# A change to a kernel

A Trainium2 kernel in raw Bass. Each change is traced through the code before it is run; then its result is given, and at the end why.

## The inputs

From the reference program:

~~~python
D_MODEL = 1024
BATCH = 1
SEQ = 512
DEPTH = 2
D_BRANCH = 512
M_HEADS = 4
M_HEAD_DIM = D_BRANCH // M_HEADS
M_CHUNK = 64
M_CONV = 4
R_BLOCKS = 8
R_BLOCK_DIM = D_BRANCH // R_BLOCKS
R_CONV = 4
R_C = 8.0
A_HEADS = 8
A_HEAD_DIM = D_BRANCH // A_HEADS
IDX_HEADS = 8
IDX_DIM = 64
TOPK_MAX = 256
Q_BLOCK = 128
ROPE_THETA = 10000.0
D_FF = 3 * D_MODEL
FFN_CONV = 3
EPS = 1e-6
IN_SPLITS = (
    2 * D_BRANCH,
    D_BRANCH,
    D_BRANCH,
    M_HEADS,
    M_HEADS,
    D_BRANCH,
    D_BRANCH,
    D_BRANCH,
    D_BRANCH,
    D_BRANCH,
    IDX_HEADS * IDX_DIM,
    IDX_DIM,
    IDX_HEADS,
    3 * D_MODEL,
)
N_IN = sum(IN_SPLITS)
CHUNK = 64
D_RWKV = D_MODEL // 2
HEAD_SIZE = 64
N_HEADS = D_RWKV // HEAD_SIZE
D_DECAY_LORA = max(32, int(round(1.8 * D_MODEL ** 0.5 / 32)) * 32)
D_AAA_LORA = max(32, int(round(1.8 * D_MODEL ** 0.5 / 32)) * 32)
D_MV_LORA = max(32, int(round(0.7 * D_MODEL ** 0.5 / 32)) * 32)
D_POOL = D_MODEL // 2
N_MOD = 6 * D_MODEL
def setup_inputs(seed=0):
    out = dict(first_inputs(seed))
    for name, value in second_inputs(seed + 1).items():
        if name != "x":
            out[name + "_2"] = value
    return out
def setup_inputs(seed=0):
    import zlib
    import numpy as np
    out = dict(_drawn_inputs(seed))
    spreads = {}
    factors = {'mlstm_conv_b': 5.5,
     'mlstm_i_bias': 64.0,
     'mlstm_norm': 5.305,
     'rglru_b_a': 44.713,
     'rglru_b_x': 23.775,
     'ffn_conv_b': 3.239,
     'norm_final': 2.729,
     'v_down_2': 2.987,
     'mu_v_2': 7.021,
     'w_up_2': 8.0,
     'a0_2': 8.0,
     'v0_2': 64.0,
     'v_up_2': 2.956,
     'k_k_2': 15.22,
     'k_a_2': 4.192,
     'lnx_g_2': 10.987,
     'lnx_b_2': 60.595,
     'pool_scale_2': 9.388,
     'norm_ffn': 4.118,
     'norm2_g_2': 3.491}
    for name, (base, spread) in spreads.items():
        noise = np.random.default_rng([zlib.crc32(name.encode()), seed]).standard_normal(out[name].shape)
        drawn = base * np.exp(spread * noise) if base else spread * noise
        out[name] = __import__('jax').numpy.asarray(drawn.astype(out[name].dtype))
    for name, factor in factors.items():
        out[name] = (out[name] * factor).astype(out[name].dtype)
    return out
~~~

## The kernel

This version passes the check below. Parts that the changes do not touch are left out, as marked.

~~~python
import math
from collections import namedtuple
from contextlib import ExitStack, contextmanager
import numpy as np
import concourse.bass as bass
from concourse import mybir
FP32 = mybir.dt.float32
FP32R = mybir.dt.float32r
ALU = mybir.AluOpType
ACT = mybir.ActivationFunctionType
AX = mybir.AxisListType
P = 128
D = 1024
S = 512
DEPTH = 2
KD = D // P
ST = S // P
# ... lines 18 to 31 left out
CH = 64
NCH = S // CH
NP = 4
# ... lines 35 to 43 left out
    cols = {}
# ... lines 45 to 71 left out
class Core:
# ... lines 73 to 79 left out
    def sem(self, name):
        if name not in self.sems:
            if name not in self.idle and self.made < self.MOST:
                self.idle[name] = self.ctx.enter_context(self.nc.semaphore(name))
                self.made += 1
            self.sems[name] = self.idle.pop(name if name in self.idle else next(iter(self.idle)))
        if name not in self.used and not name.startswith(self.LASTING):
            self.used.append(name)
        return self.sems[name]
    @contextmanager
    def stage(self):
# ... lines 91 to 93 left out
        first = [n for n in nums if n - 1 not in nums]
        last = [n for n in nums if n + 1 not in nums]
# ... lines 96 to 108 left out
        self.core = core
# ... lines 110 to 177 left out
        after = self.sections[at + len(names):at + len(names) + 1] if more else []
# ... lines 179 to 193 left out
class Kernel:
    SQ, NTMP, RSTD, ROWS = 17, 12, 14, 27
    def __init__(self, tag, other=None, nc=None, ctx=None, const_dram=None):
# ... lines 197 to 204 left out
        self.core = core = Core(nc, ctx)
# ... lines 206 to 210 left out
        self.cols = core.sb("param_cols", [P, 2, P])
        self.small = core.sb("small", [P, 300])
        flat = core.sb("arena", [P, 52 * S + 16])
        self.arena = flat[:, 0:52 * S].rearrange("p (a n) -> p a n", n=S)
# ... lines 215 to 218 left out
        self.ps = ctx.enter_context(nc.psum_tensor("banks", [P, 8, S], FP32))
# ... lines 220 to 226 left out
    def c(self, name):
        a, b = CONST_COLS[name]
        return self.const[:, a:b]
    def col(self, name, j=0):
# ... lines 231 to 238 left out
    def params(self, bank=5):
        nc, core, ps = self.nc, self.core, self.ps
        zero, came, turned, cols_ok = (core.sem(self.tag + "rows_zero"), core.sem(self.tag + "param_in"),
# ... lines 242 to 258 left out
        def dve_part(dve):
            dve.wait_ge(turned, 1)
# ... lines 261 to 308 left out
        sem = self.core.sem
# ... lines 310 to 323 left out
    def six_dve(self, dve, n, j):
        def add(to, other):
            self.nc.vector.tensor_tensor(self.sq(to), self.sq(to), self.sq(other), ALU.add).then_inc(n.pair, 1)
# ... lines 327 to 337 left out
    def sum_columns(self, pe, n, sq, cols, first, last):
# ... lines 339 to 341 left out
        for t in range(ST):
            ins = self.nc.tensor.matmul(self.ps[:, 4 + t, 0:w], sq[:, t * P:t * P + P], cols,
# ... lines 344 to 347 left out
    def spread_pe(self, pe, n, rstd, bank, wait=True):
        if wait:
            pe.wait_ge(n.rstd, 1)
        for t in range(ST):
            ins = self.nc.tensor.matmul(self.ps[:, bank, t * P:t * P + P], rstd[:, t:t + 1].to_broadcast([P, P]),
                                        self.c("ident"), start=True, stop=True)
        ins.then_inc(n.spread, 1)
# ... lines 355 to 433 left out
    def merge(self, srcs, gate, acc_at, prod_at, out, first_bank=None, last_gates=None):
        nc, core, ring, ps, A = self.nc, self.core, self.ring, self.ps, self.arena
        u = self.u0["branch"]
        sem = core.sem
# ... lines 438 to 444 left out
        def act_part(act):
            for b in range(n_br):
# ... lines 447 to 449 left out
                if b or not first_made:
                    nc.scalar.activation(dst, self.tiles(srcs[b], 4), ACT.Copy).then_inc(y_hi, 1)
# ... lines 452 to 486 left out
        def dve_part(dve):
            def lo_of(b):
                dve.wait_ge(y_hi, b + 1 - first_made)
                hl = slice(4 * (b % 2), 4 * (b % 2) + 4)
                nc.vector.tensor_tensor(self.lo[:, hl, :], self.tiles(srcs[b], 4),
                                        self.hi[:, hl, :].bitcast(FP32), ALU.subtract).then_inc(y_lo, 1)
# ... lines 493 to 526 left out
class Outer:
    def __init__(self, k, tag, name, pairs, source, base=0, gate=None, first=2, cut=False):
        self.cut, self.tag = cut, tag
        self.k, self.pairs, self.source, self.base, self.gate, self.first = k, pairs, source, base, gate, first
# ... lines 531 to 545 left out
    def hi(self, act, i, s):
        self.k.nc.scalar.activation(self.k.hi[:, self.at(i, s), :], self.source(i, s), ACT.Copy).then_inc(self.hi_ok, 1)
    def lo(self, dve, i, s):
        k = self.k
        dve.wait_ge(self.hi_ok, i * 2 + (s + 1))
        k.nc.vector.tensor_tensor(k.lo[:, self.at(i, s), :], self.source(i, s), k.hi[:, self.at(i, s), :].bitcast(FP32),
                                  ALU.subtract).then_inc(self.lo_ok, 1)
    def slot_pe(self, pe, i, s, first):
# ... lines 554 to 559 left out
        for kk in range(width):
            op = self.base + 2 * s + kk
            for m in range(KD):
# ... lines 563 to 565 left out
                ins = three_pass(k.nc, k.ps[:, m, :], (wh[:, kk, cols], wl[:, kk, cols]),
                                 (k.hi[:, op, :], k.lo[:, op, :]), first and kk == 0, False)
                if kk == 0 and m == 0:
                    ins.then_inc(ring.tile[s], 1)
                elif kk == width - 1 and m == KD - 1:
                    ins.then_inc(ring.done[s], 1)
    def last_pe(self, pe, between):
# ... lines 573 to 577 left out
        for n, m in enumerate(self.order):
            cols = slice(m * P, m * P + P)
            for kk in (0, 1):
                op = self.base + 2 * s + kk
                ins = three_pass(k.nc, k.ps[:, m, :], (wh[:, kk, cols], wl[:, kk, cols]),
                                 (k.hi[:, op, :], k.lo[:, op, :]), False, kk == 1)
                if n == 0 and kk == 0:
                    ins.then_inc(ring.tile[s], 1)
                elif n == KD - 1 and kk == 1:
                    ins.then_inc(ring.done[s], 1)
                elif kk == 1:
                    ins.then_inc(self.tile_ok, 1)
            between(n)
    def early(self):
        last = self.pairs - 1
# ... lines 593 to 691 left out
    def norm_twice(self, nxt):
        k, n, last_u = self.k, self.n, self.u0 + self.pairs
        ps, nc = k.ps, k.nc
# ... lines 695 to 735 left out
        def final_x(dve):
            dve.wait_ge(n.spread, 2)
            for m in range(KD):
                g = nxt.col("first_gain", m)
                ins = nc.vector.scalar_tensor_tensor(k.x[:, m, :], k.x[:, m, :], g, ps[:, 5, :], ALU.mult, ALU.mult)
            ins.then_inc(k.core.sem("x_final"), 1)
# ... lines 742 to 744 left out
class First(Kernel):
    AQ, AK, AV, QI, KI, SC, YB, T = 0, 4, 8, 12, 16, 17, 21, 25
# ... lines 747 to 819 left out
    def top_rounds(self, dve, qt, r0, r1):
        A, w, best = self.arena, (qt + 1) * P, self.small[:, 0:8]
        total = A[:, self.SC + qt, 0:w]
        left = A[:, self.SC, 2 * P:2 * P + w] if qt == 1 else A[:, self.AV + 2, 0:w]
# ... lines 824 to 831 left out
    def branch_inputs(self, n, rope_dram, small_dram, before, after=None, raw=None):
        nc, core, ring, ps, A = self.nc, self.core, self.ring, self.ps, self.arena
        u, sem, pad = self.u0, core.sem, self.pad
        i_bias, f_bias, w_a, w_x = small_dram
        cos, sin = A[:, 46, :], A[:, 47, :]
        turned = [A[:, self.T, :], A[:, self.T + 1, :]]
# ... lines 838 to 853 left out
        LT = [A[:, self.QI + 1 + i, :] for i in range(3)]
# ... lines 855 to 859 left out
        table_in, turn_ok, turn_used = sem("table_in"), sem("turned"), sem("turned_used")
# ... lines 861 to 1043 left out
        def rope_act(act, i, u_, b):
            self.wait_tile(act, u_, b)
            act.wait_ge(turn_used, i)
            for q in range(4):
                ins = nc.scalar.activation(turned[b % 2][32 * q:32 * q + 32, :],
                                           ps[32 * swapped(q):32 * swapped(q) + 32, b, :], ACT.Copy)
            ins.then_inc(turn_ok, 1)
# ... lines 1051 to 1059 left out
        def pad_act(act, i, u_, b):
# ... lines 1061 to 1063 left out
            nc.scalar.activation(pad[b % 2][:, 3:3 + S], ps[:, b, :], ACT.Copy).then_inc(ring.bank_free[b], 1)
# ... lines 1065 to 1074 left out
        def lru_gates_act(act, j):
# ... lines 1076 to 1080 left out
            for m, name in ((0, "lru_ba"), (1, "lru_bx")):
                for q in (0, 1):
                    r = slice(64 * q, 64 * q + 64)
                    ins = nc.scalar.activation(LT[m][r, :], ps[64 * m:64 * m + 64, 4 + q, :], ACT.Sigmoid,
                                               bias=self.col(name, j)[r, :])
                ins.then_inc(rl_ok, 1)
# ... lines 1087 to 1096 left out
        def act_part(act):
# ... lines 1098 to 1100 left out
            for q in range(4):
                ins = nc.scalar.activation(turned[1][32 * q:32 * q + 32, :],
                                           ps[32 * swapped(q):32 * swapped(q) + 32, 1, :], ACT.Copy)
            ins.then_inc(turn_ok, 1)
# ... lines 1105 to 1147 left out
            for b in range(4):
                self.wait_tile(act, u["mv"], 3)
                nc.scalar.activation(self.values[:, b, :, 0:P], ps[:, b, :].rearrange("p (h d) -> p h d", h=4),
                                     ACT.Copy).then_inc(ring.bank_free[b], 1)
# ... lines 1152 to 1195 left out
            for h in (0, 1):
# ... lines 1197 to 1201 left out
                nc.scalar.activation(A[:, self.YA + h, :], ps[:, turn_bank[h], :], ACT.Copy,
                                     scale=self.col("mlstm_norm", h)).then_inc(yt_used, 1)
            for b in range(4):
                self.wait_tile(act, u["av"], 3)
                nc.scalar.activation(A[:, self.AV + b, :], ps[:, b, :], ACT.Copy).then_inc(ring.bank_free[b], 1)
        tt_, ts_, stt_ = nc.vector.tensor_tensor, nc.vector.tensor_scalar, nc.vector.scalar_tensor_tensor
        def rope_dve(dve, i, dst, b):
# ... lines 1209 to 1212 left out
            tt_(dst, dst, turned[b % 2], ALU.add).then_inc(turn_used, 1)
# ... lines 1214 to 1253 left out
        def conv_dve(dve, i, b, w, j, dst, taps, jw):
# ... lines 1255 to 1257 left out
            for t in range(1, taps):
                dve.drain()
                ins = stt_(dst, src[:, t:t + S], self.col(w + "_w", jw + t * self.conv_tiles[w]), dst,
                           ALU.mult, ALU.add)
            ins.then_inc(conv_ok, 1)
        def gap_dve(dve, h):
# ... lines 1264 to 1266 left out
            for j in range(ST):
                e = prob[:, off[j]:off[j] + S - j * P]
                ts_(e, ps[:, 7, j * P:S], am[:, j, h:h + 1], 0.0, ALU.subtract, ALU.max).then_inc(gap, 1)
# ... lines 1270 to 1278 left out
        def value_dve(dve, h):
            head = lambda v: v[:, 4 * h:4 * h + 4]
            blocks = lambda v: v.rearrange("p (t d) -> p t d", t=ST)
            wide = lambda v: head(v).unsqueeze(2).to_broadcast([P, ST, P])
# ... lines 1283 to 1294 left out
            tt_(y, value_at[:, :, 0:P], wide(rcp), ALU.mult).then_inc(pv_used, 1)
# ... lines 1296 to 1300 left out
            tt_(y, y, wide(stat), ALU.add).then_inc(cent, 1)
# ... lines 1302 to 1468 left out
    def gates_attention(self):
        nc, core, ring, ps, A = self.nc, self.core, self.ring, self.ps, self.arena
        u = self.u0["gates"]
        sem = core.sem
        att, biased, negmax, p_sum, p_t, pt_ok, pt_used, y_ps, y_ok, yt, yt_ok = (
            sem("att"), sem("att_biased"), sem("neg_max"), sem("probs"), sem("probs_t"), sem("probs_t_ok"),
            sem("pv_done"), sem("y_ps"), sem("y_tm"), sem("y_t"), sem("y_t_used"))
# ... lines 1476 to 1479 left out
        SC = 64 ** -0.5
# ... lines 1481 to 1568 left out
        def att_act(act, n0):
            qt = order[n0]
            n = (qt + 1) * P
            for h in range(A_HEADS):
# ... lines 1573 to 1579 left out
                nc.scalar.activation(prob_t[c % 2][:, 0:n], ps[:, 5, 0:n], ACT.Copy).then_inc(pt_ok, 1)
# ... lines 1581 to 1619 left out
        def att_dve(dve, n0):
# ... lines 1621 to 1640 left out
            nc.vector.tensor_tensor(A[:, self.SC + qt, :].rearrange("p (h d) -> p h d", h=A_HEADS),
                                    ps[:, 6, :].rearrange("p (h d) -> p h d", h=A_HEADS),
                                    tot.unsqueeze(2).to_broadcast([P, A_HEADS, 64]), ALU.mult).then_inc(y_ok, 1)
# ... lines 1644 to 1674 left out
    def ffn_up(self, n, ada, mod_at, params, down):
        adav = ada.rearrange("(k p) n -> p k n", p=P)
        ada_w, acc, turned = self.tiles(0, KD), self.arena[:, 20, :], self.arena[:, 9, :]
# ... lines 1678 to 1682 left out
        nc, core, ring, ps, A = self.nc, self.core, self.ring, self.ps, self.arena
        u = self.u0["up"]
        sem = core.sem
# ... lines 1686 to 1691 left out
        LAST = 11
# ... lines 1693 to 1700 left out
                        last = nc.tensor.matmul(ps[32 * r:32 * r + 32, 4, 0:48], self.c("ident2")[:, 32 * g:32 * g + 32],
                                                columns[:, r, :], start=(g == 0), stop=(g == 1))
# ... lines 1703 to 1708 left out
        def act_part(act):
            act.wait_ge(pad_zero, 1)
            def turn(i):
                act.wait_ge(ada_used, i + 1)
                act.dma_start(ada_w, adav[:, :, bass.ds(i * 512, 512)]).then_inc(ada_in, 16)
                for t in (0, 1):
                    self.wait_tile(act, i + u, t)
                    nc.scalar.activation(pad[t][:, 3:3 + S], ps[:, t, :], ACT.Copy)\
                        .then_inc(ring.bank_free[t], 1)
                    act.drain().then_inc(pad_ok, 1)
                self.schedule.hi(act, i + (u + 1), 0)
                for t in (0, 1):
                    act.wait_ge(conv_ok, i * 2 + (t + 1))
                    nc.scalar.activation(g[t], g[t], ACT.Gelu_apprx_tanh).then_inc(gelu_ok, 1)
# ... lines 1723 to 1730 left out
        def dve_part(dve):
# ... lines 1732 to 1734 left out
            def conv(i):
                for t in (0, 1):
# ... lines 1737 to 1741 left out
                    for k in (1, 2):
                        dve.drain()
                        ins = nc.vector.scalar_tensor_tensor(g[t], pad[t][:, 1 + k:1 + k + S], w[k], g[t],
                                                             ALU.mult, ALU.add)
                    ins.then_inc(conv_ok, 1)
            def condition(i):
                dve.wait_ge(ada_in, i * 16 + 16)
                nc.vector.tensor_scalar(acc, ada_w[:, 0, :], c_act[:, 0:1], None, ALU.mult)
                for k in range(1, KD):
                    dve.drain()
                    ins = nc.vector.scalar_tensor_tensor(acc, ada_w[:, k, :], c_act[:, k:k + 1], acc,
                                                         ALU.mult, ALU.add)
                ins.then_inc(ada_used, 1)
# ... lines 1755 to 1772 left out
            condition(LAST).then_inc(mod_sums, 1)
# ... lines 1774 to 1784 left out
        def bank_ready(pe, m):
            if m < 4:
                pe.wait_ge(ring.bank_free[m], u + LAST + 1)
# ... lines 1788 to 1794 left out
        A = self.arena
# ... lines 1796 to 1852 left out
class Second(Kernel):
    R, K, V, B, KK, G, GG, YB = 0, 4, 8, 12, 16, 20, 24, 28
# ... lines 1855 to 1857 left out
    KB_TM, V_TM, BB_TM = 40, 32, 44
# ... lines 1859 to 1874 left out
    def sections(self, w_in, v_down, proj_a, proj_b, w_out, gu, down):
# ... lines 1876 to 1880 left out
        def columns(v, first, other=SLOT, step=512):
# ... lines 1882 to 1894 left out
        half = lambda b: b[:, 0:1024]
# ... lines 1896 to 1927 left out
    def inputs(self, n, pool_w, lora_w, x_final, final_x=None):
        nc, core, ring, ps, A = self.nc, self.core, self.ring, self.ps, self.arena
        u = self.u0
        sem = core.sem
# ... lines 1932 to 1934 left out
        wide = A[:, 42:44, :].rearrange("p a n -> p (a n)")[:, 0:S + 16]
# ... lines 1936 to 1941 left out
        W = 16
        mu_buf, mu_row, _ = self.param_at["mu"]
        def shift_act(act, n, u_, b):
            self.wait_tile(act, u_, b)
            act.wait_ge(shift_ok, n)
            nc.scalar.activation(pad[b % 2][:, W:W + S], ps[:, b, :], ACT.Copy).then_inc(ring.bank_free[b], 1)
# ... lines 1948 to 1955 left out
        def pool_out(act, g):
            act.wait_ge(pool_prod, g + 1)
            nc.scalar.activation(A[:, self.YB + g, :], ps[:, 4 + g, :], ACT.Copy,
                                 scale=self.col("pool_scale", g)).then_inc(pool_read, 1)
# ... lines 1960 to 2002 left out
        def pool_step(act, g):
# ... lines 2004 to 2007 left out
            nc.scalar.activation(pad[0][:, W:W + S], ps[:, g, :], ACT.Copy).then_inc(ring.bank_free[g], 1)
# ... lines 2009 to 2092 left out
    def prepare(self, v_first):
        nc, core, ring, ps, A = self.nc, self.core, self.ring, self.ps, self.arena
        u = self.u0["gates_b"]
        sem = core.sem
# ... lines 2097 to 2103 left out
        t_ok, t_used = sem("tm_turned"), sem("tm_used")
        WUA, GU0, GUV = (A[:, self.LW + j, :] for j in range(3))
        L0, L1, L2 = (A[:, self.LORA + j, :] for j in range(3))
        T = [A[:, self.TMP + j, :] for j in range(4)]
# ... lines 2108 to 2133 left out
        def pe_part(pe):
# ... lines 2135 to 2165 left out
            for n, (src, _, g) in enumerate(jobs):
                if n == 0:
                    pe.wait_ge(gg, 4)
                elif n == 1 and self.l:
                    pe.wait_ge(vv, 4)
                elif n == 2:
                    pe.wait_ge(root, 4)
                elif n == 3:
                    pe.wait_ge(bv_ok, 4)
                elif n == 4:
# ... lines 2176 to 2179 left out
                for cc in (0, 1):
                    for pr in range(NP):
                        for h in (0, 1):
                            q = self.halves(h)
                            col = (cc * NP + pr) * CH
                            tok = (2 * g + cc) * CH
                            last = nc.tensor.matmul(ps[q, turn_bank[n % 4], col:col + CH], A[q, src + pr, tok:tok + CH],
                                                    self.c("ident")[q, q], start=True, stop=True)
                last.then_inc(t_ok, 1)
# ... lines 2189 to 2196 left out
        def act_part(act):
            for j in range(4):
# ... lines 2199 to 2201 left out
                nc.scalar.activation(T[0], ps[:, 4, :], ACT.Sigmoid, bias=self.col("w0", j)).then_inc(dec, 1)
                nc.scalar.activation(A[:, self.B + j, :], ps[:, 5, :], ACT.Sigmoid, bias=self.col("a0", j))\
                    .then_inc(aa, 1)
                if self.l:
                    act.wait_ge(lora_v, j + 1)
                    nc.scalar.activation(T[1], ps[:, 7, :], ACT.Sigmoid, bias=self.col("v0", j)).then_inc(vv, 1)
                nc.scalar.activation(A[:, self.GG + j, :], ps[:, 6, :], ACT.Copy).then_inc(gg, 1)
# ... lines 2209 to 2224 left out
            for n, (_, dst, g) in enumerate(jobs):
                act.wait_ge(t_ok, n + 1)
                nc.scalar.activation(A[:, dst + g, :], ps[:, turn_bank[n % 4], :], ACT.Copy,
# ... lines 2228 to 2230 left out
        def dve_part(dve):
# ... lines 2232 to 2235 left out
            for j in range(4):
                r, kx, v, b, kk, g, vf = (A[:, x + j, :] for x in (self.R, self.K, self.V, self.B, self.KK,
                                                                   self.G, self.VF))
                ts_(kk, kx, self.col("k_k", j), None, ALU.mult)
# ... lines 2240 to 2245 left out
                if self.l:
                    tt_(X0, vf, v, ALU.subtract)
# ... lines 2248 to 2254 left out
                ts_(X0, b, 1.0, self.col("k_a", j), ALU.subtract, ALU.mult)
# ... lines 2256 to 2258 left out
                stt_(T[3], r, self.col("r_k", j), kx, ALU.mult, ALU.mult).then_inc(rk_ok, 1)
# ... lines 2260 to 2274 left out
                k3, e3 = (y.rearrange("p (c t) -> p c t", t=CH) for y in (kk, T[0]))
                tt_(k3[:, :, 1:CH], k3[:, :, 1:CH], e3[:, :, 0:CH - 1], ALU.mult)
                tt_(kx, kx, T[1], ALU.mult)
                tt_(b, b, T[1], ALU.mult)
                nc.vector.tensor_copy(egl[:, 8 * j:8 * j + 8].unsqueeze(2), e3[:, :, CH - 1:CH])
# ... lines 2280 to 2284 left out
                self.schedule.lo(dve, u + 3, s)
        return Parts(sp_part, pe_part, act_part, dve_part)
    def halves(self, h):
        return slice(64 * h, 64 * h + 64)
    def scan(self):
        nc, core, ps, A = self.nc, self.core, self.ps, self.arena
        sem = core.sem
        AT, W = A[:, 48, :], A[:, 49, :]
# ... lines 2293 to 2309 stand in the diff
                                                            sem("scan_y_read"))
        wide = lambda m: m.unsqueeze(1).to_broadcast([P, 8, CH])
        as3 = lambda v: v.rearrange("p (u n) -> p u n", n=CH)
        LEVELS = (2, 4, 8, 16, 32)
        cols = lambda cc, pr: slice((cc * NP + pr) * CH, (cc * NP + pr) * CH + CH)
        quarter = lambda pr: slice(pr * CH, pr * CH + CH)
        upper = lambda pr: slice(256 + pr * CH, 256 + pr * CH + CH)
        LAST = len(LEVELS) - 1
        def pe_part(pe):
            def key_products(g, cc, pr, bank, left):
                tok = slice((2 * g + cc) * CH, (2 * g + cc) * CH + CH)
                for h in (0, 1):
                    q = self.halves(h)
                    out = ps[q, bank + cc, :].rearrange("p (a n) -> p a n", a=2)[:, :, quarter(pr)]
                    last = nc.tensor.matmul(out, A[q, left + pr, tok], A[q, self.R + pr:self.KK + pr + 1:self.KK, tok],
                                            start=True, stop=True)
                return last
            def start_products(g):
                for cc in (0, 1):
                    for pr in range(NP):
                        last = key_products(g, cc, pr, 0, self.B)
                last.then_inc(start_ps, 1)
            def outer_products(g):
                for cc in (0, 1):
                    for pr in range(NP):
                        last = key_products(g, cc, pr, 2, self.K)
                last.then_inc(outer_ps, 1)
            def output(g, cc, pr):
                tok = slice((2 * g + cc) * CH, (2 * g + cc) * CH + CH)
                for h in (0, 1):
# ... lines 2340 to 2354 stand in the diff
                pe.wait_ge(r_ok, 2 * g + cc + 1)
# ... lines 2356 to 2365 stand in the diff
                    q, col = self.halves(h), cols(cc, pr)
# ... lines 2367 to 2401 stand in the diff
                pe.wait_ge(s_ok, 2 * g + 1)
                for pr in range(NP):
                    last = right_side(g, 0, pr)
                last.then_inc(r_ps, 1)
            for b in range(4):
                pe.wait_ge(self.ring.bank_free[b], self.u0["gates_a"] + 1)
            start_products(0)
            outer_products(0)
            pe.wait_ge(sem("tm_used"), 12)
            for g in range(-1, 3):
                k = g + 1
                if g >= 0:
                    first_right(g)
                pe.wait_ge(a_ok, k + 1)
# ... lines 2416 to 2421 stand in the diff
                            elif n == 2:
                                pe.wait_ge(pk_ok, g + 1)
                                pe.wait_ge(pb_ok, g + 1)
                                if g:
                                    pe.wait_ge(y_used, 2 * g)
                            elif n == 4:
                                pe.wait_ge(u_ok, 2 * g + 2)
                        for pr in range(NP):
                            last = w_product(cc, pr)
                            if g >= 0:
                                if n == 1 and pr % 2:
                                    s = update(g, 0, 2 * cc + pr // 2)
                                elif n == 2 and pr % 2:
                                    y = output(g, 0, 2 * cc + pr // 2)
                                elif n == 4 and pr % 2:
                                    s = update(g, 1, 2 * cc + pr // 2)
                        last.then_inc(w_ps, 1)
                    if g >= 0:
                        if n == 1 or n == 4:
                            s.then_inc(s_ps, 1)
                        elif n == 2:
                            y.then_inc(y_ps, 1)
                            pe.wait_ge(s_ok, 2 * g + 2)
                            for pr in range(NP):
                                last = right_side(g, 1, pr)
# ... lines 2447 to 2454 stand in the diff
                if g >= 0:
                    pe.wait_ge(y_used, 2 * g + 1)
# ... lines 2457 to 2463 stand in the diff
            for pr in range(NP):
                last = update(3, 0, pr)
            last.then_inc(s_ps, 1)
            pe.wait_ge(pk_ok, 4)
            pe.wait_ge(pb_ok, 4)
            pe.wait_ge(y_used, 6)
            for pr in range(NP):
                last = output(3, 0, pr)
            last.then_inc(y_ps, 1)
            pe.wait_ge(s_ok, 8)
            for pr in range(NP):
                last = right_side(3, 1, pr)
            last.then_inc(r_ps, 1)
            solve(3, 1)
            pe.wait_ge(u_ok, 8)
            pe.wait_ge(y_used, 7)
            for pr in range(NP):
                last = output(3, 1, pr)
            last.then_inc(y_ps, 1)
# ... lines 2483 to 2498 stand in the diff
                                     ACT.Copy).then_inc(y_used, 1)
            def keep_right(c):
                act.wait_ge(r_ps, c + 1)
# ... lines 2502 to 2511 stand in the diff
                keep_output(g, 0)
                keep_right(2 * g + 1)
# ... lines 2514 to 2520 stand in the diff
            half = lambda v, cc: v.rearrange("p (c n) -> p c n", c=2)[:, cc, :]
            both = lambda v: v.rearrange("p b (u n) -> p b u n", n=CH)
# ... lines 2523 to 2545 stand in the diff
                last.then_inc(pb_ok, 1)
            def next_state(c):
                old, new = state[c % 2], state[1 - c % 2]
                dve.wait_ge(s_ps, c + 1)
# ... lines 2550 to 2598 stand in the diff
    def mixed(self):
        nc, core, ring, ps, A = self.nc, self.core, self.ring, self.ps, self.arena
        u = self.u0["gates_a"] + 1
        sem = core.sem
        cent, sq_ok, var_ok, root, y_ok, yt, y_out = (sem("centred"), sem("sq_tm"), sem("var"), sem("std"),
                                                      sem("y_tm"), sem("y_t"), sem("y_affine"))
        spent, half_hi, half_lo, pool_in = sem("gate_spent"), sem("branch_half_hi"), sem("branch_half_lo"), sem("pool_in")
        y = self.tiles(self.KB_TM, 4).rearrange("p g (u n) -> p (g u) n", n=CH)
        sq = self.tiles(self.V_TM, 4).rearrange("p g (u n) -> p (g u) n", n=CH)
        stat = self.small[:, 32:64]
        wide = lambda v: v.unsqueeze(2).to_broadcast([P, 32, CH])
        y_read, keys_read = sem("scan_y_read"), sem("rhs_ps")
        def sp_part(sp):
            sp.wait_ge(keys_read, NCH)
            sp.wait_ge(sem("pool_kept"), 16)
            sp.dma_start(self.tiles(self.KK, 4), self.kept_pool).then_inc(pool_in, 16)
        def pe_part(pe):
# ... lines 2616 to 2618 left out
            for pr in range(NP):
                for c in range(NCH):
                    for h in (0, 1):
                        q = self.halves(h)
                        col = ((c % 2) * NP + pr) * CH
                        last = nc.tensor.matmul(ps[q, 4 + pr, c * CH:c * CH + CH],
                                                A[q, self.KB_TM + c // 2, col:col + CH],
# ... lines 2626 to 2630 left out
        def act_part(act):
# ... lines 2632 to 2640 left out
            for s in (0, 1):
                act.wait_ge(spent, s + 1)
                nc.scalar.activation(self.hi[:, 2 * s:2 * s + 2, :], self.tiles(self.KK + 2 * s, 2), ACT.Copy)\
# ... lines 2644 to 2646 left out
            for pr in range(NP):
                act.wait_ge(yt, pr + 1)
                nc.scalar.activation(A[:, self.R + pr, :], ps[:, 4 + pr, :], ACT.Identity,
                                     scale=self.col("lnx_g", pr), bias=self.col("lnx_b", pr)).then_inc(y_out, 1)
            act.wait_ge(sem("y_gated"), 1)
        def dve_part(dve):
# ... lines 2653 to 2656 left out
            ts_(stat, stat, -1.0 / CH, None, ALU.mult)
            dve.drain()
            tt_(y, y, wide(stat), ALU.add).then_inc(cent, 1)
# ... lines 2660 to 2662 left out
            ts_(stat, stat, 1.0 / CH, EPS_GN, ALU.mult, ALU.add).then_inc(var_ok, 1)
# ... lines 2664 to 2666 left out
            tt_(y, y, wide(stat), ALU.mult).then_inc(y_ok, 1)
            self.schedule.lo(dve, u + 1, 0)
            for s in (0, 1):
                dve.wait_ge(half_hi, s + 1)
                nc.vector.tensor_tensor(self.lo[:, 2 * s:2 * s + 2, :], self.tiles(self.KK + 2 * s, 2),
                                        self.hi[:, 2 * s:2 * s + 2, :].bitcast(FP32), ALU.subtract).then_inc(half_lo, 1)
            self.schedule.lo(dve, u + 1, 1)
            for pr in range(NP):
# ... lines 2675 to 2681 left out
    def gate_up(self, n, params, down):
        nc, core, ring, ps, A = self.nc, self.core, self.ring, self.ps, self.arena
# ... lines 2684 to 2686 left out
        LAST = 10
        def pe_part(pe):
            self.pe_first(pe, u, n)
            with pe.Fori(1, LAST) as i:
                self.pe_feature(pe, i + u)
            self.pe_feature(pe, u + LAST, spent, (lambda: params.pe(pe)) if params else None)
        def act_part(act):
            def turn(i):
                for t in (0, 1):
                    self.wait_tile(act, i + u, t)
                    act.wait_ge(used, i * 2 + (t + 1))
                    nc.scalar.activation(g[t], ps[:, t, :], ACT.Silu).then_inc(silu_ok, 1)
                self.schedule.hi(act, i + (u + 1), 0)
            with act.Fori(0, LAST) as i:
                turn(i)
                self.schedule.hi(act, i + (u + 1), 1)
            turn(LAST)
# ... lines 2704 to 2706 left out
            self.schedule.hi(act, u + LAST + 1, 1)
        def dve_part(dve):
# ... lines 2709 to 2716 left out
            with dve.Fori(0, LAST) as i:
# ... lines 2718 to 2721 left out
            self.schedule.lo(dve, u + LAST + 1, 0)
            if params:
                params.dve(dve)
            product(LAST, 0)
            for s in (0, 1):
                down.lo(dve, 0, s)
            product(LAST, 1)
            self.schedule.lo(dve, u + LAST + 1, 1)
        def bank_ready(pe, m):
            if m < 4:
                pe.wait_ge(ring.bank_free[m], u + LAST + 1)
            elif m == 5 and params:
# ... lines 2734 to 2736 left out
    def output(self, down, out):
        nc, core, ps, A = self.nc, self.core, self.ps, self.arena
        sem = core.sem
        x_ok, sq_ok, sq_sum, scaled = sem("f_x"), sem("f_squared"), sem("f_sq_sum"), sem("f_scaled")
# ... lines 2741 to 2754 left out
        def turn(pe, m, ts):
            for t in ts:
                last = nc.tensor.transpose(ps[:, m // 4 * 4 + t, m % 4 * P:m % 4 * P + P],
                                           self.x[:, m, t * P:t * P + P], self.c("ident"))
            return last
# ... lines 2760 to 2781 left out
        def act_part(act):
            down.act(act)
            for m in range(KD):
                act.wait_ge(x_ok, m + 1)
# ... lines 2786 to 2840 left out
        after = self.down.early() if nxt else self.output(self.down, out_dram)
# ... lines 2842 to 2958 left out
        core = f[0].core
# ... lines 2960 to 2969 left out
def opening(k, x_dram, pos_dram, c_dram, const_dram, rope_scratch, small_dram):
    nc, core, ps, A = k.nc, k.core, k.ps, k.arena
# ... lines 2972 to 3008 left out
    def raw_act(act, tiles, banks):
        for m, b in zip(tiles, banks):
            act.wait_ge(raw_t, m + 1)
            nc.scalar.activation(k.x[:, m, :], ps[:, b, :], ACT.Copy).then_inc(n.x, 1)
# ... lines 3013 to 3075 left out
    def dve_part(dve):
        ts_, tt_, stt_ = nc.vector.tensor_scalar, nc.vector.tensor_tensor, nc.vector.scalar_tensor_tensor
# ... lines 3078 to 3118 left out
        for m in range(KD):
            dve.wait_ge(n.hi, m + 1)
            stt_(k.lo[:, m, :], ps[:, bank_of[m], :], k.col("norm_mix", m), k.hi[:, m, :].bitcast(FP32),
                 ALU.mult, ALU.subtract).then_inc(n.lo, 1)
# ... lines 3123 to 3151 left out
~~~

## The check

Each version is built for the chip and then run in the instruction-level simulator with its race detector on. The run must end, and the outputs must be finite and agree with the reference within bounds. A version can fail by a data race, a semaphore race, a deadlock, NaN or inf, wrong values, a read of memory that it has not written, or a refusal by the build. The simulator fills memory that was never written with NaN and refuses most reads of bytes that still belong to an earlier tile.

## Change 1, to the kernel above

~~~diff
--- before.py
+++ after.py
@@ -2293,17 +2293,15 @@
         XX = [A[:, 50 + cc, :] for cc in (0, 1)]
         AKT, PKT = (A[:, 8 + j, :] for j in range(2))
         PBT = (A[:, 10, :], A[:, 23, :])
-        state, U = ([A[:, t, i * 256:i * 256 + 256] for i in (0, 1)] for t in (11, 20))
+        state = [A[:, 11, i * 256:i * 256 + 256] for i in (0, 1)]
+        U, first = A[:, 20, 0:256], A[:, 20:22, 256:512]
         rhs, inverse = A[:, 21, 0:256], A[:, 22, :]
-        first = (A[:, 23, :], A[:, 23, :], AKT, AKT)
         w_bank = (6, 7)
-        xt_bank, x_bank = (0, 2), (1, 3)
-        x_pair = (ps[:, 0:2, 0:256], ps[:, 2:4, 0:256])
         S_BANK, Y_BANK = 4, 5
         egl = self.small[:, 0:32].rearrange("p (j c) -> p j c", c=NCH)
         start_ps, a_ok, final = sem("products"), sem("factor_ok"), sem("inverse_ok")
         outer_ps, ak_ok, pk_ok, pb_ok = sem("outer_products"), sem("ak_ok"), sem("pk_ok"), sem("pb_ok")
-        t_ok, xt_ok = sem("start_ok"), sem("start_turned")
+        t_ok, xt_ok = sem("start_ok"), sem("turned_ok")
         w_ps, w_ok, x_ps, x_ok = sem("w_ps"), sem("w_ok"), sem("x_ps"), sem("x_ok")
         r_ps, r_ok, u_ps, u_ok, y_ps, s_ps, s_ok, y_used = (sem("rhs_ps"), sem("rhs_ok"), sem("u_ps"), sem("u_ok"),
                                                             sem("scan_y"), sem("state_ps"), sem("state_ok"),
@@ -2340,15 +2338,14 @@
                     q, col, o = self.halves(h), cols(cc, pr), quarter(pr)
                     nc.tensor.matmul(ps[q, Y_BANK, o], A[q, self.R + pr, tok], state[cc][q, o], start=True, stop=False)
                     nc.tensor.matmul(ps[q, Y_BANK, o], PKT[q, col], A[q, self.V_TM + g, col], start=False, stop=False)
-                    last = nc.tensor.matmul(ps[q, Y_BANK, o], PBT[g % 2][q, col], U[cc][q, o], start=False, stop=True)
+                    last = nc.tensor.matmul(ps[q, Y_BANK, o], PBT[g % 2][q, col], U[q, o], start=False, stop=True)
                 return last
             def right_side(g, cc, pr):
                 tok = slice((2 * g + cc) * CH, (2 * g + cc) * CH + CH)
                 for h in (0, 1):
-                    q, other, col = self.halves(h), self.halves(1 - h), cols(cc, pr)
-                    nc.tensor.matmul(ps[other, S_BANK, quarter(pr)], A[q, self.KK + pr, tok],
-                                     state[cc][q, quarter(pr)], start=True, stop=False)
-                    last = nc.tensor.matmul(ps[other, S_BANK, quarter(pr)], AKT[q, col], A[q, self.V_TM + g, col],
+                    q, col, o = self.halves(h), cols(cc, pr), quarter(pr)
+                    nc.tensor.matmul(ps[q, S_BANK, o], A[q, self.KK + pr, tok], state[cc][q, o], start=True, stop=False)
+                    last = nc.tensor.matmul(ps[q, S_BANK, o], AKT[q, col], A[q, self.V_TM + g, col],
                                             start=False, stop=True)
                 return last
             def solve(g, cc):
@@ -2356,10 +2353,9 @@
                 pe.wait_ge(final, 2 * g + cc + 1)
                 for pr in range(NP):
                     for h in (0, 1):
-                        other = self.halves(1 - h)
-                        last = nc.tensor.matmul(ps[self.halves(h), S_BANK, upper(pr)],
-                                                inverse[other, cc * 256 + pr * CH:cc * 256 + pr * CH + CH],
-                                                rhs[other, quarter(pr)], start=True, stop=True)
+                        q = self.halves(h)
+                        last = nc.tensor.matmul(ps[q, S_BANK, upper(pr)], inverse[q, cols(cc, pr)], rhs[q, quarter(pr)],
+                                                start=True, stop=True)
                 last.then_inc(u_ps, 1)
             def update(g, cc, pr):
                 for h in (0, 1):
@@ -2367,35 +2363,28 @@
                     nc.tensor.matmul(ps[q, S_BANK, quarter(pr)], A[q, self.KB_TM + g, col], A[q, self.V_TM + g, col],
                                      start=True, stop=False)
                     last = nc.tensor.matmul(ps[q, S_BANK, quarter(pr)], A[q, self.BB_TM + g, col],
-                                            U[cc][q, quarter(pr)], start=False, stop=True)
+                                            U[q, quarter(pr)], start=False, stop=True)
                 return last
             def w_product(cc, pr):
                 for h in (0, 1):
-                    q, other = self.halves(h), self.halves(1 - h)
-                    last = nc.tensor.matmul(ps[other, w_bank[cc], quarter(pr)], AT[q, cols(cc, pr)],
-                                            XX[cc][q, upper(pr)], start=True, stop=True)
+                    q = self.halves(h)
+                    last = nc.tensor.matmul(ps[q, w_bank[cc], quarter(pr)], AT[q, cols(cc, pr)], XX[cc][q, upper(pr)],
+                                            start=True, stop=True)
                 return last
             def x_products(k, n):
                 for cc in (0, 1):
+                    if n == 0:
+                        pe.wait_ge(t_ok, k + 1)
+                    else:
+                        pe.wait_ge(xt_ok, 8 * k + 2 * (n - 1) + cc + 1)
                     pe.wait_ge(w_ok, 10 * k + 2 * n + cc + 1)
-                    if n == 0:
-                        pe.wait_ge(xt_ok, 2 * k + cc + 1)
-                        if cc == 0:
-                            pe.wait_ge(pb_ok, k + 1)
-                        else:
-                            pe.wait_ge(ak_ok, max(k, 1))
-                            pe.wait_ge(pk_ok, max(k, 1))
                     for pr in range(NP):
                         for h in (0, 1):
-                            q, other, col = self.halves(h), self.halves(1 - h), cols(cc, pr)
-                            if n < LAST:
-                                nc.tensor.matmul(ps[q, x_bank[cc], quarter(pr)], XX[cc][other, quarter(pr)],
-                                                 W[other, col], start=True, stop=True)
-                                last = nc.tensor.matmul(ps[other, xt_bank[cc], quarter(pr)], W[other, col],
-                                                        XX[cc][other, quarter(pr)], start=True, stop=True)
-                            else:
-                                last = nc.tensor.matmul(ps[other, w_bank[cc], upper(pr)], W[other, col],
-                                                        XX[cc][other, quarter(pr)], start=True, stop=True)
+                            q = self.halves(h)
+                            turned = first[q, cc, quarter(pr)] if n == 0 else XX[cc][q, quarter(pr)]
+                            factor = W[q, cols(cc, pr)]
+                            left, right = (turned, factor) if n < LAST else (factor, turned)
+                            last = nc.tensor.matmul(ps[q, w_bank[cc], upper(pr)], left, right, start=True, stop=True)
                     last.then_inc(x_ps, 1)
             def first_right(g):
                 pe.wait_ge(ak_ok, g + 1)
@@ -2416,6 +2405,8 @@
                 for n in range(LAST + 1):
                     for cc in (0, 1):
                         pe.wait_ge(x_ok, 10 * k + 2 * n + cc + 1)
+                        if n == 0 and k:
+                            pe.wait_ge(final, 2 * g + cc + 1)
                         if g >= 0 and cc == 0:
                             if n == 1:
                                 pe.wait_ge(u_ok, 2 * g + 1)
@@ -2447,8 +2438,13 @@
                             last.then_inc(r_ps, 1)
                         elif n == 3:
                             solve(g, 1)
-                    if n == LAST and k < 3:
+                    if n == 2 and k < 3:
+                        pe.wait_ge(pb_ok, k + 1)
                         start_products(k + 1)
+                    elif n == 3 and g >= 0:
+                        pe.wait_ge(ak_ok, k)
+                        pe.wait_ge(pk_ok, k)
+                        outer_products(k)
                     x_products(k, n)
                     if g >= 0 and n == 0:
                         solve(g, 0)
@@ -2457,7 +2453,6 @@
                     for pr in range(NP):
                         last = output(g, 1, pr)
                     last.then_inc(y_ps, 1)
-                    outer_products(k)
             first_right(3)
             solve(3, 0)
             pe.wait_ge(u_ok, 7)
@@ -2483,16 +2478,9 @@
         def act_part(act):
             def factor(g):
                 act.wait_ge(start_ps, g + 1)
+                if g:
+                    act.wait_ge(w_ps, 10 * g)
                 nc.scalar.activation(AT.rearrange("p (b n) -> p b n", b=2), ps[:, 0:2, 256:512], ACT.Copy).then_inc(a_ok, 1)
-            def cross_start(g):
-                act.wait_ge(t_ok, g + 1)
-                for cc in (0, 1):
-                    if g:
-                        act.wait_ge(final, 2 * g - 1 + cc)
-                    for h in (0, 1):
-                        ins = nc.scalar.activation(XX[cc][self.halves(1 - h), 0:256],
-                                                   first[g][self.halves(h), cc * 256:cc * 256 + 256], ACT.Copy)
-                    ins.then_inc(xt_ok, 1)
             def keep_output(g, cc):
                 act.wait_ge(y_ps, 2 * g + cc + 1)
                 nc.scalar.activation(A[:, self.KB_TM + g, cc * 256:cc * 256 + 256], ps[:, Y_BANK, 0:256],
@@ -2502,10 +2490,9 @@
                 nc.scalar.activation(rhs, ps[:, S_BANK, 0:256], ACT.Copy).then_inc(r_ok, 1)
             def keep_solution(c):
                 act.wait_ge(u_ps, c + 1)
-                nc.scalar.activation(U[c % 2], ps[:, S_BANK, 256:512], ACT.Copy).then_inc(u_ok, 1)
+                nc.scalar.activation(U, ps[:, S_BANK, 256:512], ACT.Copy).then_inc(u_ok, 1)
             for g in (0, 1):
                 factor(g)
-                cross_start(g)
             for g in range(4):
                 keep_right(2 * g)
                 keep_solution(2 * g)
@@ -2514,7 +2501,6 @@
                 keep_solution(2 * g + 1)
                 if g < 2:
                     factor(g + 2)
-                    cross_start(g + 2)
                 keep_output(g, 1)
         def dve_part(dve):
             tt_, stt_ = nc.vector.tensor_tensor, nc.vector.scalar_tensor_tensor
@@ -2523,23 +2509,23 @@
             halves = lambda v: v.rearrange("p (b n) -> p b n", b=2)
             four = lambda m: m.unsqueeze(1).unsqueeze(1).to_broadcast([P, 2, NP, CH])
             def first_level(g):
-                dve.wait_ge(a_ok, g + 1)
-                if g:
-                    dve.wait_ge(xt_ok, 2 * g)
-                tt_(as3(first[g]), both(ps[:, 0:2, 256:512]), four(self.c("levelT1")), ALU.mult)
+                dve.wait_ge(start_ps, g + 1)
+                if g == 0:
+                    dve.wait_ge(a_ok, 1)
+                tt_(both(first), both(ps[:, 0:2, 256:512]), four(self.c("levelT1")), ALU.mult)
                 dve.drain()
-                tt_(as3(first[g]), wide(self.c("ident2")), as3(first[g]), ALU.subtract)
+                tt_(both(first), four(self.c("ident2")), both(first), ALU.subtract)
                 dve.drain().then_inc(t_ok, 1)
-            def first_inverse(g, cc):
-                nc.vector.transpose(XX[cc][:, 256:512], half(first[g], cc))
-                dve.drain().then_inc(x_ok, 1)
+            def first_inverse():
+                for cc in (0, 1):
+                    nc.vector.transpose(XX[cc][:, 256:512], first[:, cc, :]).then_inc(x_ok, 1)
             def key_mask(g):
                 dve.wait_ge(outer_ps, g + 1)
                 tt_(both(halves(AKT)), both(ps[:, 2:4, 256:512]), four(self.c("upper")), ALU.mult).then_inc(ak_ok, 1)
             def output_mask(g):
                 tt_(both(halves(PKT)), both(ps[:, 2:4, 0:256]), four(self.c("upper_eq")), ALU.mult).then_inc(pk_ok, 1)
             def solution_mask(g):
-                dve.wait_ge(start_ps, g + 1)
+                dve.wait_ge(a_ok, g + 1)
                 for cc in (0, 1):
                     last = stt_(as3(half(PBT[g % 2], cc)), as3(ps[:, cc, 0:256]), -1.0,
                                 self.c("upper_eq").unsqueeze(1).to_broadcast([P, NP, CH]), ALU.mult, ALU.mult)
@@ -2550,49 +2536,53 @@
                 tt_(new, old, ps[:, S_BANK, 0:256], ALU.add)
                 dve.drain()
                 tt_(as3(new), as3(new), egl[:, :, c:c + 1].to_broadcast([P, NP, CH]), ALU.mult).then_inc(s_ok, 1)
+            def w_mask(k, n, cc):
+                level = self.c(f"level{LEVELS[n]}").unsqueeze(1).to_broadcast([P, NP, CH])
+                dve.wait_ge(w_ps, 10 * k + 2 * n + cc + 1)
+                tt_(as3(half(W, cc)), as3(ps[:, w_bank[cc], 0:256]), level, ALU.mult).then_inc(w_ok, 1)
+            def inverse_step(k, n, cc):
+                dve.wait_ge(x_ps, 10 * k + 2 * n + cc + 1)
+                x = XX[cc][:, 256:512]
+                tt_(x, x, ps[:, w_bank[cc], 256:512], ALU.subtract).then_inc(x_ok, 1)
+            def turn(cc):
+                nc.vector.transpose(XX[cc][:, 0:256], XX[cc][:, 256:512]).then_inc(xt_ok, 1)
             dve.wait_ge(sem("tm_turned"), 12)
             nc.vector.memset(state[0], 0.0).then_inc(s_ok, 1)
             first_level(0)
-            for cc in (0, 1):
-                first_inverse(0, cc)
-            key_mask(0)
-            output_mask(0)
-            solution_mask(0)
+            first_inverse()
             for g in range(-1, 3):
                 k = g + 1
-                if g > 0:
-                    dve.wait_ge(xt_ok, 2 * k + 2)
-                    key_mask(g)
-                if g >= 0:
-                    if g == 0:
-                        dve.wait_ge(xt_ok, 2 * k + 2)
-                    solution_mask(k)
-                for n, lv in enumerate(LEVELS):
-                    level = self.c(f"level{lv}").unsqueeze(1).to_broadcast([P, NP, CH])
-                    for cc in (0, 1):
-                        dve.wait_ge(w_ps, 10 * k + 2 * n + cc + 1)
-                        tt_(as3(half(W, cc)), as3(ps[:, w_bank[cc], 0:256]), level, ALU.mult).then_inc(w_ok, 1)
-                    if g >= 0:
-                        if n == 0 and g:
-                            output_mask(g)
-                        elif n == 1:
-                            next_state(2 * g)
-                        elif n == 4:
-                            next_state(2 * g + 1)
-                    if n == LAST and k < 3:
+                w_mask(k, 0, 0)
+                w_mask(k, 0, 1)
+                solution_mask(k)
+                for n in range(LAST):
+                    if g > 0 and n == 0:
+                        output_mask(g)
+                    elif g < 0 and n == 0:
+                        key_mask(0)
+                    elif g < 0 and n == 1:
+                        output_mask(0)
+                    elif g >= 0 and n == 1:
+                        next_state(2 * g)
+                    elif n == 3 and k < 3:
                         first_level(k + 1)
                     for cc in (0, 1):
-                        dve.wait_ge(x_ps, 10 * k + 2 * n + cc + 1)
-                        if n < LAST:
-                            xx = XX[cc].rearrange("p (b n) -> p b n", b=2)
-                            tt_(xx, xx, x_pair[cc], ALU.subtract)
-                            dve.drain().then_inc(x_ok, 1)
-                        else:
-                            tt_(half(inverse, cc), XX[cc][:, 0:256], ps[:, w_bank[cc], 256:512], ALU.subtract)\
-                                .then_inc(final, 1)
-                            if k < 3:
-                                first_inverse(k + 1, cc)
-            key_mask(3)
+                        inverse_step(k, n, cc)
+                    dve.drain()
+                    for cc in (0, 1):
+                        turn(cc)
+                        w_mask(k, n + 1, cc)
+                if k < 3:
+                    dve.drain()
+                    first_inverse()
+                if g >= 0:
+                    next_state(2 * g + 1)
+                for cc in (0, 1):
+                    dve.wait_ge(x_ps, 10 * k + 2 * LAST + cc + 1)
+                    tt_(half(inverse, cc), XX[cc][:, 0:256], ps[:, w_bank[cc], 256:512], ALU.subtract).then_inc(final, 1)
+                if g >= 0:
+                    key_mask(k)
+            dve.wait_ge(y_ps, 6)
             output_mask(3)
             next_state(6)
         return Parts(None, pe_part, act_part, dve_part)
~~~

### Trace

1. Hunks in order.
- Buffers: `U` becomes one buffer `A[:, 20, 0:256]`. `first` becomes `A[:, 20:22, 256:512]`. `xt_bank`, `x_bank` and `x_pair` go. `xt_ok` is renamed to "turned_ok".
- `output`, `update`: read the single `U`. `right_side`, `solve`, `w_product`: stay in one partition half.
- `x_products`: one product per half into `w_bank` upper, with waits on `t_ok`/`xt_ok`/`w_ok`.
- PE loop: a new `final` wait at n=0; `start_products(k+1)` moves to n=2 and `outer_products(k)` to n=3.
- ACT: `factor` gains a `w_ps` wait, and `cross_start` goes.
- DVE: `first_level`, `first_inverse` and `solution_mask` change; `w_mask`, `inverse_step` and `turn` are new; the loop is reordered; a `y_ps` 6 wait precedes `output_mask(3)`.

2. Space. Tile 20 holds U in 0:256 and first cc=0 in 256:512. Tile 21 holds rhs in 0:256 and first cc=1 in 256:512. Tile 22 is `inverse`, 23 and 10 are PBT, and 11 is state. Nothing overlaps. Is tile 21's upper half free at `first_level(0)`? It is the old G range, and DVE writes it after `tm_turned` 12, where tile 23 of that range was written before. The remaining readers of G lie in left-out lines.

3. Algebra. `w_product` gives AT^T·X, that is A·X. `x_products` for n<4 gives turned^T·W = X·W, subtracted from X. At n=4, W^T·X^T is subtracted from X^T, giving the transposed inverse that `solve` uses as its stationary operand. At n=0 turned is `first`, which is X^T, and X is its DVE transpose. Does a DVE transpose suffice, since the Trainium skill's VectorE page says it only turns 32x32 blocks? The last `turn` follows n=3, level 16, when X is block diagonal in 32x32. Off-diagonal blocks are zero, so the blockwise turn is exact. Level 32 enters only in the final PE product. Values hold.

4. Halves. `right_side` writes `ps[q, S_BANK]`, `keep_right` copies in place, and `solve` reads inverse and rhs on q and writes q. The two row tiles write different quadrants of a bank. The skill's PSUM page reports collisions for row tiles in one bank × quadrant; here the quadrants differ. Accumulation pairs are adjacent in each quadrant, so the start flag on a neighbouring column clears nothing live.

5. Counts. `x_ok`: `first_inverse` gives 2, and `inverse_step` for n=0..3 gives 8, so 10 per k. PE waits 10k+2n+cc+1: k=0 n=0 wants 1,2; k=1 n=4 wants 19,20; k=3 n=4 wants 39,40. `xt_ok`: 8 per k; n=1 at k=0 wants 1,2 and n=4 at k=3 wants 31,32. `w_ok` and `w_ps` are 10 per k. `final` is 2 per k. All reachable.

6. Banks 6 and 7 now carry both products. Can PE write bank 6 upper while DVE reads its lower part? `x_products` waits `w_ok` for that cc, raised by the mask that reads it. Can `w_product(n+1, cc)` write while `inverse_step(n, cc)` reads? It waits that step's `x_ok`. Between k and k+1, `x_ok` comes early, from `first_inverse`, before the final subtraction reads the bank; `pe.wait_ge(final, 2 * g + cc + 1)` closes that, wanting 1,2 at k=1 and 5,6 at k=3.

7. Banks 0 and 1: do ACT `factor(g)` and DVE `first_level(g)` read together? At g=0 DVE waits `a_ok` 1. At g=1, DVE reads at n=3 of k=0 before `inverse_step(0,3)`; PE's n=4 w products need `x_ok` 9,10 from that step, and ACT waits `w_ps` 10. The order is DVE, then PE, then ACT. Then `solution_mask(1)` waits `a_ok` 2. `start_products(k+1)` waits `pb_ok` k+1, behind `first_level(k)` on DVE, and PE holds `a_ok` k+1. The same `w_ps` 10g wait protects AT from overwrite.

8. SBUF reuse on DVE. `inverse_step` writes X after `x_ps`, which follows PE's reads; a drain precedes `turn`. `turn` overwrites XX lower after both `x_ps` waits. `first_inverse` writes XX upper after `w_mask(k,4,1)`, so after the last w product; a drain precedes it. `first_level(k+1)` writes `first` at n=3, after `x_ps` for n=2 and so after the n=0 readers; it drains before `t_ok`. For k=3 the drain under `if k < 3` does not stand before the final read of XX lower, but `x_ps` 39 implies PE had waited `xt_ok` 31 from that turn. The next in-place read of `first_inverse` output is likewise ordered through `x_ok`, `w_ps` and `x_ps`.

9. The single U. `keep_solution(1)` waits `u_ps` 2, raised by `solve(0,1)` at n=3, after `update(0,0)` at n=1 and `output(0,0)` at n=2. `keep_solution(2)` waits on `solve(1,0)`, after `output(0,1)`. The tail has `output(3,0)` before `solve(3,1)`. TensorE matmuls complete in order by the skill's TensorE page, so the reads are over.

10. Masks. AKT: `key_mask(k)` follows `x_ps` 10k+10, after `right_side(g,1)` at n=2. PKT: `output_mask(1)` follows `w_ps` 22, after `output(0,1)`; `output_mask(3)` waits `y_ps` 6, which is `output(2,1)`. PBT[k%2] is written after `w_ps` 10k+2, past `output(k-2,1)`. Banks 2,3: `outer_products(k)` waits `ak_ok` k and `pk_ok` k; at k=2 these are `key_mask(1)` and `output_mask(1)`, both done by n=0.

11. Deadlock, run at k=1. `first_right(0)` has `ak_ok` 1 and `s_ok` 1. `a_ok` 2 comes from `factor(1)`, which needs only `start_ps` 2 and `w_ps` 10, both from k=0. n=0: `solve(0,0)` needs `final` 1. n=1: u_ok 1; DVE meets `w_ps` 13,14, then `next_state(0)` meets `s_ps` 1. n=2: `right_side(0,1)` needs `s_ok` 2, and `pb_ok` 2 is already given. n=3: `solve(0,1)` needs r_ok 2 after `keep_output(0,0)`. n=4: u_ok 2, `s_ps` 2. ACT then reaches `factor(2)` at `w_ps` 20. DVE sits in `w_mask(k,n+1,0)` before `turn(1)`, but PE's w product does not need the `xt_ok` of `turn(1)`, so no cycle. In the tail, `first_right(3)` has `ak_ok` 4 and `s_ok` 7 = memset plus states 0..5.

12. Bank 4. `next_state(2g)` is closed by the `s_ok` 2g+2 wait before `right_side(g,1)`. `next_state(2g+1)` is closed by `first_right`. ACT's reads are closed by `r_ok` in `solve` and `u_ok` before `update`.

13. Operand shapes: `both(first)` is [P,2,4,64] against `four(...)`, equal. The VectorE transpose runs SBUF to SBUF on multiples of 32. Whether "turned_ok" collides with another name is in left-out lines.

14. Nothing traced fails. The riskiest access is the ACT and DVE reading of banks 0,1, closed by `act.wait_ge(w_ps, 10 * g)`, with the shared banks 6,7 closed by the `final` wait. The forecast is a pass, with residual risk in unseen names and G readers.

Verdict before the run: it passes the check (chance of passing: 87 in 100).

### Result

The version passed the check. It also gave the right result on a Trainium2 chip.

## Why change 1 passed

A near version failed with a data race:

~~~text
RaceCondition: Single-core race (core 0)
WRITE(arena) without proper synchronization with prior op READ(arena) which is PE instruction #11116, but this WRITE is only synchronized with PE instructions through #11114.
Prior Instruction I-15722 :  PE Matmult out=[dt.float32@banks_set+2560:[[4096, 64], [1, 64]]] in=[dt.float32@arena_set+17664:[[26640, 64], [1, 64]], dt.float32@arena_set+4864:[[26640, 64], [1, 64]]] start_tensor_calc=False stop_tensor_calc=False tile_size=(64, 64) tile_position=(0, 0) 
[cut]
~~~

From that version to this one:

~~~diff
--- before.py
+++ after.py
@@ -2583,4 +2583,5 @@
                 if g >= 0:
                     key_mask(k)
+            dve.wait_ge(y_ps, 6)
             output_mask(3)
             next_state(6)
~~~

The easiest place to break is the end of the DVE part. PKT is a single buffer, `A[:, 9, :]`, and `output_mask(3)` rewrites it for the last group while PE may still be in `output(2, 1)`. Inside the loop a later wait protects it: `output_mask(1)` follows `w_ps` 22 and `output_mask(2)` follows `w_ps` 32, each raised after the preceding output was issued. No w product follows `output(2, 1)`. The last `x_ps`, 40, comes from `x_products(3, 4)`, issued before it. So `dve.wait_ge(y_ps, 6)` is the line that orders the write: `output(2, 1)` raises the sixth `y_ps`.

The near version lacks that wait. Its message names PE #11116, with output offset 2560, which is bank 5 or `Y_BANK`. The inputs at 17664 and 4864 are tile 34 column 256 (`V_TM + 2`, cc 1) and tile 9 column 256 (PKT). That is the PKT product of `output(2, 1)`, pr 0, h 0. DVE was synchronized only through #11114, likely the last x product. The message does not name the writing instruction; it is likely the multiply in `output_mask(3)`.

The rule comes from the code and the message: an overwrite of what another engine reads needs a wait that covers the last read, such as one on the increment of a matmul issued at or after it. In-order matmul completion, from the Trainium skill's TensorE page, makes `y_ps` 6 cover all of those reads.

The trace in hindsight. The forecast was right. Step 10 decided it: "`output_mask(3)` waits `y_ps` 6, which is `output(2,1)`" is exactly the pair that the near version left open. Step 14 ranked the reads of banks 0,1 as riskiest instead, but the closure was already on the page.

Steps 2 and 13 rested on left-out lines: readers of the old G range and a possible clash on "turned_ok". The simulator run settles both for the checker, and the chip run gave the right result.

To carry over. When a software-pipelined loop reuses one buffer and its last overwrite sits after the loop, check that the tail has its own wait on the last reader, because the semaphores that ordered the overwrite inside the loop may all be raised before that reader is issued.
